# A change to a kernel

A Trainium2 kernel in Tile for eight cores. Each change is traced through the code before it is run; then its result is given, and at the end why.

## The inputs

From the reference program:

~~~python
D_MODEL = 1024
BATCH = 1
SEQ = 512
DEPTH = 1
DEC_BATCH = 1
DEC_SEQ = 1024
PAST_LEN = 128
HEAD_DIM = 64
N_HEADS_DIL = 8
DIL_WIDTH = N_HEADS_DIL * HEAD_DIM
N_HEADS_GLA = 4
GLA_DK = 64
GLA_DV = 128
GLA_KEY_WIDTH = N_HEADS_GLA * GLA_DK
GLA_WIDTH = N_HEADS_GLA * GLA_DV
GLA_RANK = 16
GLA_TAU = 16.0
GLA_CHUNK = 64
DILATED_PATTERNS = ((128, 1), (512, 4), (2048, 16))
ROT_DIM = HEAD_DIM // 4
ROPE_THETA = 500000.0
D_FF = ((8 * D_MODEL // 3 + 255) // 256) * 256
EPS = 1e-6
NEG_INF = -1e30
PROJ_SPLITS = (DIL_WIDTH, DIL_WIDTH, DIL_WIDTH, GLA_KEY_WIDTH, GLA_KEY_WIDTH, GLA_WIDTH, GLA_WIDTH, 2 * GLA_RANK)
PROJ_WIDTH = sum(PROJ_SPLITS)
PROJ_OFFSETS = tuple(int(o) for o in np.cumsum(PROJ_SPLITS)[:-1])
kernel_name = "hybrid_gla_dilated_encoder"
_drawn_inputs = setup_float32
def setup_float32(seed: int = 0) -> dict:
    key = jax.random.key(0)
    ks = jax.random.split(key, 16)
    f32 = jnp.float32
    nrm = lambda k, shape, scale: jax.random.normal(k, shape, f32) * scale
    gain = lambda k, n: jnp.ones((DEPTH, n), f32) + nrm(k, (DEPTH, n), 0.02)
    return {
        "x_prompt": nrm(ks[0], (BATCH, SEQ, D_MODEL), 1.0),
        "x_sample": nrm(ks[1], (DEC_BATCH, DEC_SEQ, D_MODEL), 1.0),
        "g_mix": gain(ks[2], D_MODEL),
        "w_in": nrm(ks[3], (DEPTH, D_MODEL, PROJ_WIDTH), D_MODEL ** -0.5),
        "w_gate_f": nrm(ks[4], (DEPTH, GLA_RANK, GLA_KEY_WIDTH), GLA_RANK ** -0.5),
        "b_gate_f": nrm(ks[5], (DEPTH, GLA_KEY_WIDTH), 0.1),
        "w_gate_b": nrm(ks[6], (DEPTH, GLA_RANK, GLA_KEY_WIDTH), GLA_RANK ** -0.5),
        "b_gate_b": nrm(ks[7], (DEPTH, GLA_KEY_WIDTH), 0.1),
        "g_gla": gain(ks[8], GLA_DV),
        "w_out": nrm(ks[9], (DEPTH, D_MODEL, D_MODEL), D_MODEL ** -0.5),
        "g_ffn": gain(ks[10], D_MODEL),
        "w_ffn_gate": nrm(ks[11], (DEPTH, D_MODEL, D_FF), D_MODEL ** -0.5),
        "w_ffn_up": nrm(ks[12], (DEPTH, D_MODEL, D_FF), D_MODEL ** -0.5),
        "w_ffn_down": nrm(ks[13], (DEPTH, D_FF, D_MODEL), D_FF ** -0.5),
        "g_final": jnp.ones((D_MODEL,), f32) + nrm(ks[14], (D_MODEL,), 0.02),
    }
def setup_float32(seed=0):
    import zlib
    import numpy as np
    out = dict(_drawn_inputs(seed))
    spreads = {}
    factors = {'g_mix': 3.054,
     'b_gate_f': 3.951,
     'b_gate_b': 4.172,
     'g_gla': 6.339,
     'g_ffn': 4.206,
     'g_final': 2.873}
    for name, (base, spread) in spreads.items():
        noise = np.random.default_rng([zlib.crc32(name.encode()), seed]).standard_normal(out[name].shape)
        drawn = base * np.exp(spread * noise) if base else spread * noise
        out[name] = __import__('jax').numpy.asarray(drawn.astype(out[name].dtype))
    for name, factor in factors.items():
        out[name] = (out[name] * factor).astype(out[name].dtype)
    return out
def setup_inputs():
    return {k: jnp.asarray(v).astype(jnp.bfloat16) for k, v in setup_float32(0).items()}
~~~

## The kernel

This version passes the check below. Parts that the changes do not touch are left out, as marked.

~~~python
import numpy as np
import ml_dtypes
from concourse import mybir
import concourse.bass as bass
bf = mybir.dt.bfloat16
f32 = mybir.dt.float32
AF = mybir.ActivationFunctionType
ALU = mybir.AluOpType
# ... lines 9 to 15 stand in the diff
NM = 22
EPS = 1e-6
def input_shard_spec():
    return {}
def _consts():
    b16 = ml_dtypes.bfloat16
    p = np.arange(128)
    tok = 4 * (p % 32) + p // 32
# ... lines 24 to 35 left out
    ident = np.eye(128)
# ... lines 37 to 40 left out
    ind = np.stack([(s < 64) / 16.0, (s >= 64) / 16.0], 1)
# ... lines 42 to 63 left out
def kernel(tc, ins, outs):
# ... lines 65 to 71 left out
    def mm(out, lhsT, rhs, key=None, start=True, stop=True):
        i = nc.tensor.matmul(out, lhsT, rhs, start=start, stop=stop, skip_group_check=True)
        if key is not None:
            k = id(key)
            if k in last_mm and last_mm[k][0] is key:
                tc.add_manual_dep(
                    i.ins, last_mm[k][1].ins.name,
                    mybir.DependencyInfo(mybir.DependencyClass.NoSync, mybir.DependencyReason.DATA),
                    reason="bank order",
                )
            last_mm[k] = (key, i)
        return i
    from contextlib import ExitStack
    es = ExitStack()
    wp = es.enter_context(tc.sbuf_pool(name="wp", bufs=1))
    xp_ = es.enter_context(tc.sbuf_pool(name="xp", bufs=1))
    mp = es.enter_context(tc.sbuf_pool(name="mp", bufs=1))
    rp = es.enter_context(tc.sbuf_pool(name="rp", bufs=2))
    class Region:
        def __init__(self, lo, hi):
            self.at, self.hi = lo, hi
            self.tags = {}
        def tile(self, shape, dt, name, tag=None):
            n = 1
            for x in shape[1:]:
                n *= x
            n = (n * mybir.dt.size(dt) + 31) // 32 * 32
            tag = tag or name
            if tag not in self.tags:
                self.tags[tag] = (self.at, n)
                self.at += n
                assert self.at <= self.hi, (name, self.at, self.hi)
            o, cap = self.tags[tag]
            assert n <= cap, (name, n, cap)
# ... lines 106 to 119 stand in the diff
    mask = wp.tile([128, 1248], bf, name="mask")
    cs = wp.tile([128, 12, 2, 8], f32, name="cs")
    off = [0]
    def nxt(n):
        a = cst[:, off[0]:off[0] + n]
        off[0] += n
        return a
    ident, aident, trif, trib = nxt(128), nxt(128), nxt(128), nxt(128)
    ind, mF, mB, pmsum, ones = nxt(2), nxt(64), nxt(64), nxt(128), nxt(2)
    selr, p64x2, pgs, pgp = nxt(128), nxt(128), nxt(128), nxt(64)
    xT = B0.tile([128, 8, 1536], bf, name="xT")
    win = B0.tile([128, 8, NCOL], bf, name="win")
    wo = wp.tile([128, 8, 1024], bf, name="wo")
    wgate = wp.tile([33, 128], bf, name="wgate")
    gmrow = wp.tile([8, 128], bf, name="gmrow")
    gm = wp.tile([128, 8], f32, name="gm")
    gm32 = wp.tile([128, 8], f32, name="gm32")
    glrT2 = [C0.tile([33, 512], bf, name=f"glrT{i}") for i in range(2)]
# ... lines 138 to 146 left out
    nc.sync.dma_start(out=win[:, :, 384:416], in_=wi[:, :, 3072:3104])
    for i, o in enumerate(offs):
        nc.sync.dma_start(out=win[:, :, i * 64:(i + 1) * 64], in_=wi[:, :, bass.ds(o, 64)])
    nc.gpsimd.memset(wgate[:], 0.0)
    nc.sync.dma_start(out=wgate[0:16, 0:64], in_=ins["w_gate_f"][0][:, bass.ds(h * 64, 64)])
    nc.sync.dma_start(out=wgate[16:32, 64:128], in_=ins["w_gate_b"][0][:, bass.ds(h * 64, 64)])
    nc.sync.dma_start(out=wgate[32:33, 0:64], in_=ins["b_gate_f"][:, bass.ds(h * 64, 64)])
    nc.sync.dma_start(out=wgate[32:33, 64:128], in_=ins["b_gate_b"][:, bass.ds(h * 64, 64)])
    nc.scalar.dma_start(out=mask[:], in_=mask_d[:, :])
    for t in range(4):
        nc.sync.dma_start_transpose(
            out=xT[:, :, 512 + t * 256:512 + (t + 1) * 256], in_=ins["x_sample"][0, t * 256:(t + 1) * 256, :])
    mhalf = wp.tile([128, 1], f32, name="mhalf")
    nc.gpsimd.memset(mhalf[:], -0.5)
    epsb = wp.tile([128, 2], f32, name="epsb")
    nc.gpsimd.memset(epsb[:, 0:1], 1024.0 * EPS)
    nc.gpsimd.memset(epsb[:, 1:2], float(np.log(0.125)))
    for i in range(2):
        nc.gpsimd.memset(glrT2[i][32:33, :], 1.0)
    gps = tpt([128, 8])
    nc.tensor.transpose(gps[:], gmrow[:], ident[0:8, 0:8])
    nc.vector.tensor_scalar(gm[:], gps[:], 32.0, None, op0=ALU.mult)
    nc.vector.tensor_copy(gm32[:], gps[:])
    def scale_win():
        for k in range(8):
            if k % 3 == 0:
                nc.scalar.activation(win[:, k, :], win[:, k, :], AF.Copy, scale=gm[:, k:k + 1])
            else:
                nc.vector.tensor_scalar(win[:, k, :], win[:, k, :], gm[:, k:k + 1], None, op0=ALU.mult)
    def rsqrt(out, in_, scale, bias):
        nc.vector.tensor_scalar(out, in_, scale, bias, op0=ALU.mult, op1=ALU.add)
        n, w = out.shape
# ... lines 179 to 184 stand in the diff
        s.i, s.nm, s.NT, s.base, s.S, s.L = si, nm, NT, base, NT * 128, NT * 32
# ... lines 186 to 191 stand in the diff
                                 qT=([64, NT, 4, 32], 0), kT=([64, s.S], 0), vr=([128, NT // 4, 4, 64], 0)).items():
            setattr(s, a, C0.tile(shp, bf, name=a + nm))
        s.dec = mp.tile([128, s.C], f32, name="dec" + nm)
        s.oall = mp.tile([s.T, 8, 128], bf, name="oall" + nm, tag="oall" + nm)
        s.orecv = mp.tile([s.T, 2, 8, 64], bf, name="orecv" + nm)
        s.gvz = (D0 if si == 0 else mp).tile([128, NT, 2, 64], bf, name="gvz" + nm)
        s.vB = mp.tile([128, NT, 64], bf, name="vB" + nm)
        nc.gpsimd.memset(s.gvz[:], 0.0)
        nc.gpsimd.memset(s.vB[0:64, NT - 1, :], 0.0)
        nc.gpsimd.memset(s.vB[64:128, 0, :], 0.0)
    C0.tags["U"] = (C0.at, 4096)
    C0.at += 4096
    C0.tags["og"] = C0.tags["U"]
    C0.tags["tB"] = (C0.at, 1024)
# ... lines 206 to 244 stand in the diff
        for t in range(4):
            nc.tensor.transpose(tp[:, t, :], pj[:, g * 4 + t, 384:416], ident)
        nc.vector.tensor_copy(glrT[0:32, :], tp[:].rearrange("p a b -> p (a b)"))
        u = big()
        for t in range(4):
            mm(u[:, t * 128:(t + 1) * 128], glrT[:, t * 128:(t + 1) * 128], wgate[:])
        ab = rp.tile([128, 512], f32, name="ab", tag="f512", bufs=1)
        la = C0.tile([128, 4, 2, 64], bf, name=f"la{nm}{g}", tag=f"la{gi % 2}")
        nc.scalar.activation(ab[:], u[:], AF.Abs)
        nc.scalar.activation(ab[:], ab[:], AF.Exp, scale=-1.0)
# ... lines 255 to 296 stand in the diff
        for n in range(C):
            for d in range(2):
                t, c = n // 2, n % 2
                j = n if d == 0 else C - 1 - n
                mm(s.kv[j // 8][d * 64:(d + 1) * 64, j % 8, :], s.kin[:, t, d, :], s.gvz[:, t, c, :])
        U = C0.tile([128, C, 64], f32, name="U" + s.nm, tag="U")
        nc.vector.tensor_copy(U[:, 0, :], s.kv[0][:, 0, :])
        for i in range(1, C - 1):
            nc.vector.scalar_tensor_tensor(U[:, i, :], U[:, i - 1, :], s.dec[:, i - 1:i], s.kv[i // 8][:, i % 8, :],
                                           op0=ALU.mult, op1=ALU.add)
        nc.vector.tensor_tensor(s.Sb[:, 0:C - 1, :], U[:, 0:C - 1, :],
                                s.dec[:, 0:C - 1].unsqueeze(2).to_broadcast([128, C - 1, 64]), op=ALU.mult)
    def gla_att(s):
        nm, NT = s.nm, s.NT
        a = [big([128, NT, 64]) for _ in range(2)]
        for t in range(NT):
            for c in range(2):
                for d in range(2):
                    dr = slice(d * 64, (d + 1) * 64)
                    mm(a[d][c * 64:(c + 1) * 64, t, :], s.KT[dr, t, c * 64:(c + 1) * 64], s.QT[dr, t, c, :])
        tB = C0.tile([128, NT, 64], bf, name="tB" + nm, tag="tB")
        nc.vector.tensor_tensor(s.Am[:], a[0][:], mF.unsqueeze(1).to_broadcast([128, NT, 64]), op=ALU.mult)
        nc.vector.tensor_tensor(tB[:], a[1][:], mB.unsqueeze(1).to_broadcast([128, NT, 64]), op=ALU.mult)
# ... lines 320 to 326 stand in the diff
                cr = slice(c * 64, (c + 1) * 64)
                am = (s.Am[cr, t, :], s.pj[cr, t, 320:384])
                lo, hi = [], []
                (lo if c == 0 else hi).append(am)
                if n > 0:
                    lo.append((s.QT[0:64, t, c, :], s.Sb[0:64, n - 1, :]))
                if n < C - 1:
                    hi.append((s.QT[64:128, t, c, :], s.Sb[64:128, C - 2 - n, :]))
                for o, lst in ((o0, lo), (o1, hi)):
                    for i, (l, r) in enumerate(lst):
                        mm(o[cr, t, :], l, r, key=o, start=(t == 0 and i == 0), stop=(i == len(lst) - 1))
        og = C0.tile([128, s.NT, 64], f32, name="og" + s.nm, tag="og")
        nc.scalar.activation(og[:], o0[:], AF.Copy)
        if s.i == 1:
            nc.vector.tensor_tensor(s.oall[:, :, 64:128], o1[:], og[:], op=ALU.add)
        else:
            ov = s.oall[:].rearrange("p (t h) f -> p t h f", h=2)
            for c in range(2):
                for hh in range(2):
                    q = slice(c * 64 + hh * 32, c * 64 + hh * 32 + 32)
                    nc.vector.tensor_tensor(ov[c * 32:(c + 1) * 32, :, hh, 64:128], o1[q], og[q], op=ALU.add)
    def dil_pre(s, g):
        nm, pj = s.nm, s.pj
        gs = slice(g * 4, g * 4 + 4)
        qk = pj[:, gs, 0:128].rearrange("p t (a c) -> p t a c", a=2)
        x1, x2 = qk[:, :, :, 0:8], qk[:, :, :, 8:16]
        ti = s.base // 128 + g * 4
        co = cs[:, ti:ti + 4, 0, :].unsqueeze(2).to_broadcast([128, 4, 2, 8])
        sn = cs[:, ti:ti + 4, 1, :].unsqueeze(2).to_broadcast([128, 4, 2, 8])
        r = [D0.tile([128, 4, 2, 8], f32, name=f"r{i}{nm}{g}", tag=f"r{i}") for i in range(4)]
        nc.vector.tensor_tensor(r[0][:], x1, co, op=ALU.mult)
        nc.vector.tensor_tensor(r[1][:], x2, sn, op=ALU.mult)
        nc.gpsimd.tensor_tensor(r[2][:], x1, sn, op=ALU.mult)
        nc.gpsimd.tensor_tensor(r[3][:], x2, co, op=ALU.mult)
        nc.vector.tensor_tensor(x1, r[0][:], r[1][:], op=ALU.subtract)
        nc.gpsimd.tensor_tensor(x2, r[2][:], r[3][:], op=ALU.add)
# ... lines 363 to 371 stand in the diff
        nc.scalar.activation(s.vr[:, g], vps[:], AF.Copy)
    def dil(s, t):
        NT, L, nm, pj, qT, kT, vr = s.NT, s.L, s.nm, s.pj, s.qT, s.kT, s.vr
        W = 256 + L
        kTr = kT[:].rearrange("p (l r) -> p r l", r=4)
        sp = big()
        v = 1 if t == 0 else (2 if t == NT - 1 else 0)
        mm(sp[:, 0:256], aident, mask[:, v * 256:(v + 1) * 256], key=sp, start=True, stop=False)
        m0 = 768 + 224 - 32 * t
        mm(sp[:, 256:W], aident, mask[:, m0:m0 + L], key=sp, start=False, stop=False)
        qt = qT[:, t].rearrange("p r l -> p (r l)")
        mm(sp[:, 0:128], qt, kT[:, t * 128:(t + 1) * 128], key=sp, start=False, stop=False)
        if t + 1 < NT:
            mm(sp[:, 128:192], qt, kT[:, (t + 1) * 128:(t + 1) * 128 + 64], key=sp, start=False, stop=False)
        if t > 0:
            mm(sp[:, 192:256], qt, kT[:, t * 128 - 64:t * 128], key=sp, start=False, stop=False)
        for r in range(4):
            mm(sp[r * 32:(r + 1) * 32, 256:W], qT[:, t, r, :], kTr[:, r, :], key=sp, start=False, stop=True)
# ... lines 390 to 398 stand in the diff
            nc.tensor.transpose(tp[:, b, :], P[:, b * 128:(b + 1) * 128], ident)
        PT = D0.tile([128, 4, 128], bf, name=f"PT{nm}{t}", tag=f"PT{t % 2}")
        if t % 2 == 0:
            nc.vector.tensor_copy(PT[:, 0:nb], tp[:, 0:nb])
# ... lines 403 to 414 stand in the diff
        else:
            for hh in range(2):
                q = slice(hh * 64, (hh + 1) * 64)
# ... lines 418 to 424 stand in the diff
                i.ins, stream[-3].ins.name,
                mybir.DependencyInfo(mybir.DependencyClass.Sync, mybir.DependencyReason.SCHED_ONLY),
                reason="weight stream depth",
            )
        stream.append(i)
    def load_first():
        wov = ins["w_out"][0].rearrange("(k p) c -> p k c", p=128)
        wr = wp.tile([128, 8, 512], bf, name="wr", tag="w8k")
        for a in range(2):
            wload(wr[:, 4 * a:4 * a + 4, :], wi[:, 4 * a:4 * a + 4, 2560:3072])
        for a in range(4):
            wload(wo[:, 2 * a:2 * a + 2, :], wov[:, 2 * a:2 * a + 2, :])
        return wr
    def load_up(lo, hi):
        wgv = ins["w_ffn_gate"][0].rearrange("(k p) c -> p k c", p=128)
        wuv = ins["w_ffn_up"][0].rearrange("(k p) c -> p k c", p=128)
        for a in range(lo, hi):
            sl = slice(a * 256, (a + 1) * 256)
            for lst, v, nme in ((wg, wgv, "wg"), (wu, wuv, "wu")):
                t = xp_.tile([128, 8, 256], bf, name=f"{nme}{a}", offset=(2 * a + (nme == "wu")) * 4096)
                wload(t[:], v[:, :, sl])
                lst.append(t)
    def load_down():
        wdv = ins["w_ffn_down"][0].rearrange("(m p) c -> p m c", p=128)
        for a in range(11):
            t = xp_.tile([128, 2, 1024], bf, name=f"wd{a}", offset=RC[0] + a * 4096)
            wload(t[:], wdv[:, 2 * a:2 * a + 2, :])
            wd.append(t)
# ... lines 453 to 455 left out
    for ui, nm in enumerate("pab"):
        u = Unit()
        u.i, u.nm, u.s = ui, nm, (s0 if ui == 0 else s1)
        u.o = 64 if ui == 2 else 0
        u.xown = wp.tile([128, 512], bf, name="xown" + nm)
        units.append(u)
    up_, ua, ub = units
    def own_loads():
        xp = ins["x_prompt"][0].rearrange("(s1 l s2 r) d -> s1 s2 r l d", s1=4, l=32, s2=2, r=2)
        xs = ins["x_sample"][0].rearrange("(s l hf r) d -> s hf r l d", s=8, l=32, hf=2, r=2)
        for u in units:
            for hh in range(2):
# ... lines 468 to 483 stand in the diff
        ss = mp.tile([128, 1], f32, name=nm + u.nm)
        nc.scalar.activation(junk[:], src, AF.Square, accum_out=ss[:])
        rst = mp.tile([128, 1], f32, name="r" + nm + u.nm)
# ... lines 487 to 493 stand in the diff
        return rst
    def rproj(s, us, wr, gg):
        T = s.T
        hT = mp.tile([128, 8, T], bf, name="hxT" + s.nm, tag="fm" + s.nm)
        for u in us:
# ... lines 499 to 515 stand in the diff
        nc.scalar.activation(e[0:T], ps[0:T], AF.Tanh, scale=0.5)
        s.rs = mp.tile([T, 4, 128], bf, name="rs" + s.nm)
        nc.vector.scalar_tensor_tensor(e[0:T], e[0:T], 1.0, ps[0:T], op0=ALU.add, op1=ALU.mult)
        nc.vector.scalar_tensor_tensor(s.rs[:], e[0:T].rearrange("p (a b) -> p a b", a=4), 0.5,
                                       gg[0:T].unsqueeze(1).to_broadcast([T, 4, 128]), op0=ALU.mult, op1=ALU.mult)
    def a2a(s):
        with tc.collective(replica_groups=GROUPS, shared_outs=[s.orecv[:]], sems=1) as cc:
            (r,) = cc.sems
            inc = cc.remote_dma_broadcast_einops(s.orecv[:], s.oall[:], remote_sem=r, rearrange="R p S (a d) -> S p a R d", sizes={"a": 2})
# ... lines 525 to 530 left out
    def outproj_pre(s):
        T = s.T
        og = s.orecv[:, 1].rearrange("p (h a) d -> p h a d", a=2)
        sq = rp.tile([128, 4, 2, 64], f32, name="sqo", tag="f512", bufs=1)
        nc.vector.tensor_tensor(sq[0:T], og, og, op=ALU.mult)
        st = mp.tile([T, 4], f32, name="sto" + s.nm)
        nc.vector.tensor_reduce(st[:], sq[0:T], axis=AX.XY, op=ALU.add)
        rsqrt(st[:], st[:], 1.0 / 128.0, EPS)
        on = s.rs[:].rearrange("p h (a d) -> p h a d", a=2)
        rv = on
# ... lines 541 to 557 stand in the diff
                   key=ps, start=(k == 0), stop=(k == K - 1))
        nc.vector.tensor_tensor(out[:], ps[:], res[:], op=ALU.add)
    def outproj(u, gf):
        u.x2 = mp.tile([128, 512], f32, name="x2p") if u.i == 0 else D1.tile([128, 512], f32, name="x2" + u.nm)
        mat(u, u.s.oT, lambda k, hh: wo[:, k, hh * 512:(hh + 1) * 512], 8, u.xown, u.x2)
# ... lines 563 to 569 stand in the diff
            u.s.h2T = mp.tile([128, 8, u.s.T], bf, name="h2T" + u.s.nm, tag="oall" + u.s.nm)
        nc.vector.tensor_copy(u.s.h2T[:, :, u.o:u.o + 64].rearrange("p (a j) t -> p j a t", a=2), tp[:])
    def ffn_up(s):
        T = s.T
        s.hid = (mp if s.i == 0 else D1).tile([128, NM, T], bf, name="hid" + s.nm)
# ... lines 575 to 581 stand in the diff
                    for k in range(8):
                        mm(ps[:, gi, i, :], w[mi // 2][:, k, (mi % 2) * 128:(mi % 2) * 128 + 128], s.h2T[:, k, :],
                           key=ps, start=(i == 0 and gi == 0 and k == 0), stop=(k == 7))
            e = rp.tile([128, per, T], f32, name="eg", tag="eg")
            g = ps[:, 0, 0:n, :]
            u = ps[:, 1, 0:n, :]
            nc.scalar.activation(e[:, 0:n], g, AF.Tanh, scale=0.5)
            nc.vector.scalar_tensor_tensor(e[:, 0:n], e[:, 0:n], 1.0, g, op0=ALU.add, op1=ALU.mult)
            nc.vector.scalar_tensor_tensor(s.hid[:, m0:m0 + n, :], e[:, 0:n], 0.5, u, op0=ALU.mult, op1=ALU.mult)
    def final(u, gfin, every):
        mat(u, u.s.hid, lambda k, hh: wd[k // 2][:, k % 2, hh * 512:(hh + 1) * 512], NM, u.x2, u.x2)
        r3 = rowstat(u.x2[:], u, "s3")
        u.y = mp.tile([128, 512], bf, name="y" + u.nm, tag="tok" + u.nm)
        nc.vector.scalar_tensor_tensor(u.y[:], u.x2[:], r3[:], gfin[:], op0=ALU.mult, op1=ALU.mult)
        gather(u, every)
        if u.i == 0:
            op = outs[0][0].rearrange("(s1 l s2 r) d -> r l s1 s2 d", s1=4, l=32, s2=2, r=2)
        else:
            op = outs[1][0].rearrange("(s l hf r) d -> hf r l s d", s=8, l=32, hf=2, r=2)[u.i - 1]
        for hh in range(2):
            for r in range(2):
                q = hh * 64 + r * 32
                eng = nc.sync if r == 0 else nc.scalar
                if u.i:
                    eng.dma_start(out=op[r, :, :, hh * 512:(hh + 1) * 512], in_=every[q:q + 32])
                else:
                    for s2 in range(2):
                        eng.dma_start(out=op[r, :, :, s2, hh * 512:(hh + 1) * 512],
                                      in_=every[q:q + 32].rearrange("p (a b) d -> p b a d", b=2)[:, s2])
    def shift_v(s):
# ... lines 612 to 644 stand in the diff
    rproj(s1, units[1:], wr, gg)
    ffn_up(s0)
# ... lines 647 to 657 stand in the diff
~~~

## The check

Each version is built for the chip and then run in the instruction-level simulator with its race detector on. The run must end, and the outputs must be finite and agree with the reference within bounds. A version can fail by a data race, a semaphore race, a deadlock, NaN or inf, wrong values, a read of memory that it has not written, or a refusal by the build. The simulator fills memory that was never written with NaN and refuses most reads of bytes that still belong to an earlier tile. Tile gives a tile its slot at its first write; tiles of one tag take their slots in the order in which the code first writes them, while other ready work may be reordered; a deadlock over slots is found when the kernel is built.

## Change 1, to the kernel above

~~~diff
--- before.py
+++ after.py
@@ -9,7 +9,7 @@
 AX = mybir.AxisListType
 GROUPS = [list(range(8))]
 ALPHA = 201.0 / 256.0
-LN2B = 8 * 226.0 / 256.0
+LN2B = 226.0 / 256.0
 NEG = -1e30
 NCOL = 416
 DFF = 2816
@@ -106,14 +106,18 @@
             return xp_.tile(list(shape), dt, name=name, offset=o)
     RA, RB, RC, RD = (0, 57344), (57344, 90112), (90112, 135168), (135168, 145408)
     B0, C0, D0, D1 = Region(*RB), Region(*RC), Region(*RD), Region(*RD)
-    pb = es.enter_context(tc.psum_pool(name="pb", bufs=4))
-    pt = es.enter_context(tc.psum_pool(name="pt", bufs=2))
-    pa = es.enter_context(tc.psum_pool(name="pa", bufs=2))
+    pb = es.enter_context(tc.psum_pool(name="pb", bufs=3))
+    pf = es.enter_context(tc.psum_pool(name="pf", bufs=2))
+    pt = es.enter_context(tc.psum_pool(name="pt", bufs=4))
+    pa = es.enter_context(tc.psum_pool(name="pa", bufs=4))
+    okey = Region(0, 0)
     def big(shape=(128, 512), dt=f32):
         return pb.tile(list(shape), dt, name="big", tag="big")
+    def fb(shape=(128, 512), dt=f32):
+        return pf.tile(list(shape), dt, name="fb", tag="fb")
     def tpt(shape, dt=bf):
         return pt.tile(list(shape), dt, name="tp", tag="tp")
-    def acc(shape=(128, 512), dt=f32):
+    def acc(shape=(128, 64), dt=f32):
         return pa.tile(list(shape), dt, name="acc", tag="acc")
     nc.scalar.preload_act_table_set("natural_log_exp_and_others")
     cst = wp.tile([128, cst_np.shape[1]], bf, name="cst")
@@ -179,6 +183,10 @@
         nc.gpsimd.tensor_tensor(out, out, mhalf[0:n, 0:1].to_broadcast([n, w]), op=ALU.pow)
     class Seg:
         pass
+    D0.tags["dg"] = (D0.at, 2048)
+    for i in range(2):
+        D0.tags[f"P{i}"] = (D0.at, 1024)
+        D0.at += 1024
     segs = []
     for si, (nm, NT, base) in enumerate((("p", 4, 0), ("s", 8, 512))):
         s = Seg()
@@ -186,6 +194,8 @@
         s.T = 64 if si == 0 else 128
         s.C = NT * 2
         s.G = NT // 4
+        s.rstd = []
+        s.la = []
         segs.append(s)
         for a, (shp, tn) in dict(pj=([128, NT, NCOL], 0), QT=([128, NT, 2, 64], 0), KT=([128, NT, 128], 0),
                                  kin=([128, NT, 2, 64], 0), Am=([128, NT, 64], 0), Sb=([128, s.C, 64], 0),
@@ -206,39 +216,34 @@
     C0.at += 1024
     s0, s1 = segs
     gcount = [0]
-    def phase1(s, g):
-        base, nm, pj = s.base, s.nm, s.pj
-        ssp = acc([128, 4])
-        gi = gcount[0]
-        gcount[0] += 1
-        sq = xp_.tile([128, 8, 512], bf, name=f"sq{gi}", offset=32768 + 8192 * gi)
-        xs = xT[:, :, base + g * 512: base + (g + 1) * 512]
+    def gram(s, g):
+        base = s.base
+        ps = big([128, 4, 128])
         for t in range(4):
-            q = slice(t * 128, (t + 1) * 128)
-            nc.scalar.activation(sq[:, 0:3, q], xs[:, 0:3, q], AF.Square)
-            nc.vector.tensor_tensor(sq[:, 3:7, q], xs[:, 3:7, q], xs[:, 3:7, q], op=ALU.mult)
-            nc.gpsimd.tensor_tensor(sq[:, 7:8, q], xs[:, 7:8, q], xs[:, 7:8, q], op=ALU.mult)
+            q = slice(base + (g * 4 + t) * 128, base + (g * 4 + t + 1) * 128)
             for k in range(8):
-                mm(ssp[:, t:t + 1], sq[:, k, q], ones[:, 0:1],
-                   key=ssp, start=(t == 0 and k == 0), stop=(k == 7))
-        if gi == 0:
-            scale_win()
-        rstd = mp.tile([128, 4], f32, name="rstd" + nm + str(g))
-        nc.scalar.activation(rstd[:], ssp[:], AF.Ln, bias=epsb[:, 0:1])
+                mm(ps[:, t, :], xT[:, k, q], xT[:, k, q], key=ps, start=(t == 0 and k == 0), stop=(k == 7))
+        dg = D0.tile([128, 4, 128], f32, name=f"dg{s.nm}{g}", tag="dg")
+        ss = mp.tile([128, 4], f32, name=f"ss{s.nm}{g}")
+        nc.vector.tensor_tensor(dg[:], ps[:], ident.unsqueeze(1).to_broadcast([128, 4, 128]), op=ALU.mult)
+        nc.vector.tensor_reduce(ss[:], dg[:], axis=AX.X, op=ALU.add)
+        rstd = mp.tile([128, 4], f32, name="rstd" + s.nm + str(g))
+        nc.scalar.activation(rstd[:], ss[:], AF.Ln, bias=epsb[:, 0:1])
         nc.scalar.activation(rstd[:], rstd[:], AF.Exp, scale=-0.5)
-        for tt in range(4):
-            t = g * 4 + tt
-            ps = big()
-            for k in range(8):
-                mm(ps[:, :NCOL], xT[:, k, base + t * 128: base + (t + 1) * 128], win[:, k, :],
-                   start=(k == 0), stop=(k == 7))
-            if t % 2 == 0:
-                nc.scalar.activation(pj[:, t, :], ps[:, :NCOL], AF.Copy, scale=rstd[:, tt:tt + 1])
-            else:
-                nc.vector.tensor_scalar(pj[:, t, :], ps[:, :NCOL], rstd[:, tt:tt + 1], None, op0=ALU.mult)
-    def gate(s, g):
-        nm, pj, C = s.nm, s.pj, s.C
-        gs = slice(g * 4, g * 4 + 4)
+        s.rstd.append(rstd)
+    def proj(s, t):
+        base, pj = s.base, s.pj
+        ps = big()
+        for k in range(8):
+            mm(ps[:, :NCOL], xT[:, k, base + t * 128: base + (t + 1) * 128], win[:, k, :],
+               start=(k == 0), stop=(k == 7))
+        r = s.rstd[t // 4][:, t % 4:t % 4 + 1]
+        if t % 2 == 0:
+            nc.scalar.activation(pj[:, t, :], ps[:, :NCOL], AF.Copy, scale=r)
+        else:
+            nc.vector.tensor_scalar(pj[:, t, :], ps[:, :NCOL], r, None, op0=ALU.mult)
+    def gateA(s, g):
+        nm, pj = s.nm, s.pj
         gi = g + s.i
         glrT = glrT2[gi % 2]
         tp = tpt([32, 4, 128])
@@ -255,42 +260,46 @@
         nc.scalar.activation(ab[:], ab[:], AF.Ln, bias=1.0)
         nc.vector.scalar_tensor_tensor(la[:].rearrange("p a b c -> p (a b c)"), u[:], 0.0, ab[:],
                                        op0=ALU.min, op1=ALU.subtract)
+        s.la.append(la)
+    def decay(s):
+        dps = big([128, s.C])
+        for tt in range(s.NT):
+            la, t = s.la[tt // 4], tt % 4
+            for c in range(2):
+                mm(dps[0:64, 2 * tt + c:2 * tt + c + 1], la[:, t, 0, :], ind[:, c:c + 1])
+                j = s.C - 1 - (2 * tt + c)
+                mm(dps[64:128, j:j + 1], la[:, t, 1, :], ind[:, c:c + 1])
+        nc.scalar.activation(s.dec[:], dps[:], AF.Exp)
+    def gateB(s, g):
+        nm, pj, la = s.nm, s.pj, s.la[g]
+        gs = slice(g * 4, g * 4 + 4)
+        gi = g + s.i
         bps = big([128, 4, 2, 64])
         for t in range(4):
             for d, m1 in enumerate((trif, trib)):
                 mm(bps[:, t, d, :], m1, la[:, t, d, :])
-        if g == 0:
-            s.dps = acc([128, C])
-        fd = g == 0
-        for t in range(4):
-            tt = g * 4 + t
-            for c in range(2):
-                mm(s.dps[0:64, 2 * tt + c:2 * tt + c + 1], la[:, t, 0, :], ind[:, c:c + 1], key=s.dps, start=fd)
-                j = C - 1 - (2 * tt + c)
-                mm(s.dps[64:128, j:j + 1], la[:, t, 1, :], ind[:, c:c + 1], key=s.dps, start=fd)
-                fd = False
         eb = D0.tile([128, 4, 2, 64], bf, name="eb" + nm + str(g), tag=f"eb{gi % 2}")
         en = D0.tile([128, 4, 2, 64], bf, name="en" + nm + str(g), tag=f"en{gi % 2}")
         nc.scalar.activation(en[:], bps[:], AF.Exp, scale=-1.0)
         nc.scalar.activation(eb[:], bps[:], AF.Exp, bias=epsb[:, 1:2])
-        if g == s.G - 1:
-            nc.scalar.activation(s.dec[:], s.dps[:], AF.Exp)
         gq = pj[:, gs, 128:192].unsqueeze(2).to_broadcast([128, 4, 2, 64])
         gk = pj[:, gs, 192:256].unsqueeze(2).to_broadcast([128, 4, 2, 64])
         qin = C0.tile([128, 4, 2, 64], bf, name=f"qin{nm}{g}", tag=f"qin{gi % 2}")
         nc.vector.tensor_tensor(s.kin[:, gs], gk, en[:], op=ALU.mult)
         nc.vector.tensor_tensor(qin[:], gq, eb[:], op=ALU.mult)
-        tq = tpt([128, 2, 4, 128])
-        for t in range(4):
-            nc.tensor.transpose(tq[:, 0, t, :], qin[:, t].rearrange("p a b -> p (a b)"), ident)
-            nc.tensor.transpose(tq[:, 1, t, :], s.kin[:, g * 4 + t].rearrange("p a b -> p (a b)"), ident)
         for c in range(2):
             cr = slice(c * 64, (c + 1) * 64)
             nc.gpsimd.tensor_copy(s.gvz[cr, gs, c, :], pj[cr, gs, 320:384])
-        nc.scalar.activation(s.KT[:, gs, :], tq[:, 1], AF.Copy)
-        nc.vector.tensor_copy(
-            s.QT[:, gs].rearrange("p t c (r l) -> p (t c) r l", r=4),
-            tq[:, 0].rearrange("p t (c l r) -> p (t c) r l", c=2, r=4))
+        for i, (src, dst) in enumerate(((qin, s.QT), (s.kin[:, gs], s.KT))):
+            tq = tpt([128, 4, 128])
+            for t in range(4):
+                nc.tensor.transpose(tq[:, t, :], src[:, t].rearrange("p a b -> p (a b)"), ident)
+            if i == 1:
+                nc.scalar.activation(dst[:, gs, :], tq[:], AF.Copy)
+            else:
+                nc.vector.tensor_copy(
+                    dst[:, gs].rearrange("p t c (r l) -> p (t c) r l", r=4),
+                    tq[:].rearrange("p t (c l r) -> p (t c) r l", c=2, r=4))
     def gla_kv(s):
         C = s.C
         s.kv = [big([128, 8, 64]) for _ in range(C // 8)]
@@ -320,7 +329,7 @@
         nc.vector.tensor_tensor(s.Am[:], s.Am[:], tB[:], op=ALU.add)
     def gla_out(s):
         C = s.C
-        o0, o1 = acc([128, s.NT, 64]), acc([128, s.NT, 64])
+        o0, o1 = big([128, s.NT, 64]), big([128, s.NT, 64])
         for t in range(s.NT):
             for c in range(2):
                 n = 2 * t + c
@@ -363,9 +372,9 @@
         tq = tpt([128, 4, 128])
         for t in range(4):
             nc.tensor.transpose(tq[:, t, :], pj[:, g * 4 + t, 0:128], ident)
-        nc.vector.tensor_copy(s.qT[:, gs], tq[0:64].rearrange("p t (l r) -> p t r l", r=4))
+        nc.vector.tensor_scalar(s.qT[:, gs], tq[0:64].rearrange("p t (l r) -> p t r l", r=4), 0.125, None, op0=ALU.mult)
         nc.scalar.activation(s.kT[:, g * 512:(g + 1) * 512], tq[64:128].rearrange("p a b -> p (a b)"), AF.Copy)
-        vps = acc([128, 4, 64])
+        vps = tpt([128, 4, 64], f32)
         for t in range(4):
             for r_ in range(4):
                 mm(vps[t * 32:(t + 1) * 32, r_, :], selr[:, r_ * 32:(r_ + 1) * 32], pj[:, g * 4 + t, 256:320])
@@ -390,9 +399,8 @@
         mx = rp.tile([128, 1], f32, name="mx")
         rs = rp.tile([128, 1], f32, name="rs")
         P = D0.tile([128, 512], bf, name=f"P{nm}{t}", tag=f"P{t % 2}")
-        nc.vector.tensor_reduce(mx[:], sp[:, 0:W], axis=AX.X, op=ALU.max)
-        nc.vector.tensor_scalar(mx[:], mx[:], -0.125, None, op0=ALU.mult)
-        nc.scalar.activation(P[:, 0:W], sp[:, 0:W], AF.Exp, bias=mx[:], scale=0.125, accum_out=rs[:])
+        nc.vector.tensor_reduce(mx[:], sp[:, 0:W], axis=AX.X, op=ALU.max, negate=True)
+        nc.scalar.activation(P[:, 0:W], sp[:, 0:W], AF.Exp, bias=mx[:], accum_out=rs[:])
         tp = tpt([128, 4, 128])
         nb = W // 128
         for b in range(nb):
@@ -403,12 +411,12 @@
         else:
             nc.scalar.activation(PT[:, 0:nb], tp[:, 0:nb], AF.Copy)
         o = acc([128, 64])
-        mm(o[:], PT[:, 0, :], pj[:, t, 256:320], key=o, start=True, stop=False)
-        mm(o[:], PT[:, 1, :], s.vB[:, t, :], key=o, start=False, stop=False)
+        mm(o[:], PT[:, 0, :], pj[:, t, 256:320], key=okey, start=True, stop=False)
+        mm(o[:], PT[:, 1, :], s.vB[:, t, :], key=okey, start=False, stop=False)
         for b in range(L // 128):
             for r in range(4):
                 mm(o[r * 32:(r + 1) * 32, :], PT[:, 2 + b, r * 32:(r + 1) * 32], vr[:, b, r, :],
-                   key=o, start=False, stop=(b == L // 128 - 1))
+                   key=okey, start=False, stop=(b == L // 128 - 1))
         nc.vector.reciprocal(rs[:], rs[:])
         if s.i == 1:
             nc.vector.tensor_scalar(s.oall[:, t, 0:64], o[:], rs[:], None, op0=ALU.mult)
@@ -418,7 +426,11 @@
                 nc.vector.tensor_scalar(s.oall[:, 2 * t + hh, 0:64], o[q], rs[q], None, op0=ALU.mult)
     wg, wu, wd = [], [], []
     stream = []
+    small = []
     def wload(out, in_):
+        for f in small[:2]:
+            f()
+        del small[:2]
         i = nc.sync.dma_start(out=out, in_=in_)
         if len(stream) >= 3:
             tc.add_manual_dep(
@@ -468,16 +480,16 @@
                 for r in range(2):
                     src = (xp[bass.ds(pid // 2, 1), bass.ds(pid % 2, 1), r, :, hh * 512:(hh + 1) * 512] if u.i == 0
                            else xs[bass.ds(pid, 1), u.i - 1:u.i, r, :, hh * 512:(hh + 1) * 512])
-                    nc.sync.dma_start(out=u.xown[hh * 64 + r * 32: hh * 64 + r * 32 + 32, :],
-                                      in_=src.rearrange("a b l d -> (a b l) d"))
+                    small.append(lambda o=u.xown[hh * 64 + r * 32: hh * 64 + r * 32 + 32, :],
+                                 i=src.rearrange("a b l d -> (a b l) d"): nc.sync.dma_start(out=o, in_=i))
         gg = wp.tile([128, 128], bf, name="gg")
-        nc.sync.dma_start(out=gg[:], in_=ins["g_gla"][0].unsqueeze(0).to_broadcast([128, 128]))
+        small.append(lambda: nc.sync.dma_start(out=gg[:], in_=ins["g_gla"][0].unsqueeze(0).to_broadcast([128, 128])))
         return gg
     def gain(src, nme):
         g = wp.tile([128, 512], bf, name=nme)
         for hh in range(2):
-            nc.sync.dma_start(out=g[hh * 64:(hh + 1) * 64],
-                              in_=src[hh * 512:(hh + 1) * 512].unsqueeze(0).to_broadcast([64, 512]))
+            small.append(lambda hh=hh: nc.sync.dma_start(
+                out=g[hh * 64:(hh + 1) * 64], in_=src[hh * 512:(hh + 1) * 512].unsqueeze(0).to_broadcast([64, 512])))
         return g
     def rowstat(src, u, nm):
         junk = mp.tile([128, 512], bf, name="junk" + nm + u.nm, tag="tok" + u.nm)
@@ -487,7 +499,7 @@
         hi = mp.tile([128, 2], bf, name="h" + nm + u.nm)
         nc.vector.tensor_copy(hi[:, 0:1], ss[:])
         nc.vector.tensor_tensor(hi[:, 1:2], ss[:], hi[:, 0:1], op=ALU.subtract)
-        st = acc([128, 1])
+        st = fb([128, 1])
         mm(st[:], pmsum, hi[:, 0:1], key=st, start=True, stop=False)
         mm(st[:], pmsum, hi[:, 1:2], key=st, start=False, stop=True)
         rsqrt(rst[:], st[:], 1.0 / 1024.0, EPS)
@@ -499,17 +511,19 @@
             r0 = rowstat(u.xown[:], u, "sx")
             hx = mp.tile([128, 512], bf, name="hx" + u.nm, tag="tok" + u.nm)
             nc.vector.tensor_scalar(hx[:], u.xown[:], r0[:], None, op0=ALU.mult)
-            tp = acc([128, 4, 2, 64])
+            tp = fb([128, 4, 2, 64])
             for j in range(4):
                 mm(tp[:, j].rearrange("p a b -> p (a b)"), hx[:, j * 128:(j + 1) * 128], p64x2)
             for a in range(2):
                 if s.i == 0:
-                    nc.vector.tensor_copy(hT[:, a * 4:a * 4 + 4, :], tp[:, :, a, :])
+                    nc.vector.tensor_tensor(hT[:, a * 4:a * 4 + 4, :], tp[:, :, a, :],
+                                            gm32[:, a * 4:a * 4 + 4].unsqueeze(2).to_broadcast([128, 4, 64]), op=ALU.mult)
                 else:
-                    nc.vector.tensor_copy(
+                    nc.vector.tensor_tensor(
                         hT[:, a * 4:a * 4 + 4, :].rearrange("p j (c h q) -> p j c h q", c=2, h=2)[:, :, :, u.i - 1, :],
-                        tp[:, :, a, :].rearrange("p j (c q) -> p j c q", c=2))
-        ps = big()
+                        tp[:, :, a, :].rearrange("p j (c q) -> p j c q", c=2),
+                        gm32[:, a * 4:a * 4 + 4].unsqueeze(2).unsqueeze(3).to_broadcast([128, 4, 2, 32]), op=ALU.mult)
+        ps = fb()
         for k in range(8):
             mm(ps[0:T, :], hT[:, k, :], wr[:, k, :], start=(k == 0), stop=(k == 7))
         e = rp.tile([128, 512], f32, name="er", tag="f512", bufs=1)
@@ -541,17 +555,17 @@
         for hh in range(4):
             nc.vector.scalar_tensor_tensor(on[:, hh], og[:, hh], st[:, hh:hh + 1], rv[:, hh], op0=ALU.mult, op1=ALU.mult)
         s.oT = mp.tile([128, 8, T], bf, name="oT" + s.nm, tag="fm" + s.nm)
-        tp = tpt([128, 4, T])
+        tp = fb([128, 4, T], bf)
         for j in range(4):
             nc.tensor.transpose(tp[:, j, :], s.orecv[:, 0, 2 * j:2 * j + 2, :].rearrange("p a d -> p (a d)"), ident[0:T, 0:T])
         nc.scalar.activation(s.oT[:, 0:4], tp[:], AF.Copy)
-        tg = acc([128, 4, T])
+        tg = fb([128, 4, T])
         perm = pgp[0:64, :] if s.i == 0 else pgs
         for j in range(4):
             mm(tg[:, j, :], on[:, j].rearrange("p a d -> p (a d)"), perm)
         nc.vector.tensor_copy(s.oT[:, 4:8], tg[:])
     def mat(u, lT, w, K, res, out):
-        ps = acc()
+        ps = fb()
         for k in range(K):
             for hh in range(2):
                 mm(ps[hh * 64:(hh + 1) * 64, :], lT[:, k, u.o:u.o + 64], w(k, hh),
@@ -563,7 +577,7 @@
         r2 = rowstat(u.x2[:], u, "s2")
         h2 = mp.tile([128, 512], bf, name="h2" + u.nm, tag="tok" + u.nm)
         nc.vector.scalar_tensor_tensor(h2[:], u.x2[:], r2[:], gf[:], op0=ALU.mult, op1=ALU.mult)
-        tp = tpt([128, 4, 2, 64])
+        tp = fb([128, 4, 2, 64], bf)
         for j in range(4):
             nc.tensor.transpose(tp[:, j].rearrange("p a b -> p (a b)"), h2[:, j * 128:(j + 1) * 128], ident)
         if not hasattr(u.s, "h2T"):
@@ -575,7 +589,7 @@
         per = 4 if s.i == 0 else 2
         for m0 in range(0, NM, per):
             n = min(per, NM - m0)
-            ps = big([128, 2, per, T])
+            ps = (fb if s.i == 0 else big)([128, 2, per, T])
             for i in range(n):
                 mi = m0 + i
                 for gi, w in enumerate((wg, wu)):
@@ -612,33 +626,59 @@
         NT = s.NT
         nc.gpsimd.tensor_copy(s.vB[0:64, 0:NT - 1, :], s.pj[0:64, 1:NT, 256:320])
         nc.gpsimd.tensor_copy(s.vB[64:128, 1:NT, :], s.pj[64:128, 0:NT - 1, 256:320])
-    def mixer(s, pre):
-        for g in range(s.G):
-            if pre or g:
-                phase1(s, g)
-            gate(s, g)
-            dil_pre(s, g)
-            if pre and g == s.G - 1:
-                load_up(5, 11)
-        shift_v(s)
-        gla_kv(s)
-        gla_att(s)
-        gla_out(s)
-        for t in range(s.NT):
-            dil(s, t)
-    phase1(s0, 0)
-    wr = load_first()
+    gram(s0, 0)
+    scale_win()
+    for t in range(4):
+        proj(s0, t)
+    gateA(s0, 0)
+    dil_pre(s0, 0)
     gg = own_loads()
     gf = gain(ins["g_ffn"][0], "gf")
-    load_up(0, 5)
-    mixer(s0, False)
+    gfin = gain(ins["g_final"][:], "gfin")
+    gram(s1, 0)
+    proj(s1, 0)
+    wr = load_first()
+    load_up(0, 7)
+    proj(s1, 1)
+    gateB(s0, 0)
+    decay(s0)
+    shift_v(s0)
+    dil(s0, 0)
+    proj(s1, 2)
+    dil(s0, 1)
+    proj(s1, 3)
+    gla_kv(s0)
+    gateA(s1, 0)
+    dil(s0, 2)
+    gla_att(s0)
+    gram(s1, 1)
+    dil(s0, 3)
+    gla_out(s0)
     a2a(s0)
-    for k in range(8):
-        nc.gpsimd.tensor_scalar(wr[:, k, :], wr[:, k, :], gm32[:, k:k + 1], None, op0=ALU.mult)
-    mixer(s1, True)
+    proj(s1, 4)
+    proj(s1, 5)
+    dil_pre(s1, 0)
+    proj(s1, 6)
+    proj(s1, 7)
+    load_up(7, 11)
+    gateA(s1, 1)
+    gateB(s1, 0)
+    dil_pre(s1, 1)
+    shift_v(s1)
+    dil(s1, 0)
+    gateB(s1, 1)
+    decay(s1)
+    dil(s1, 1)
+    gla_kv(s1)
+    dil(s1, 2)
+    gla_att(s1)
+    dil(s1, 3)
+    dil(s1, 4)
+    gla_out(s1)
+    for t in range(5, 8):
+        dil(s1, t)
     a2a(s1)
     load_down()
-    gfin = gain(ins["g_final"][:], "gfin")
     rproj(s0, units[:1], wr, gg)
     outproj_pre(s0)
     outproj(up_, gf)
@@ -647,11 +687,11 @@
     outproj_pre(s1)
     outproj(ua, gf)
     outproj(ub, gf)
+    ffn_up(s1)
     ev = [wp.tile([128, 8, 512], bf, name="ev0", tag="w8k")]
-    final(up_, gfin, ev[0])
-    ffn_up(s1)
     for i in range(2):
         ev.append(xp_.tile([128, 8, 512], bf, name=f"ev{i + 1}", offset=8192 * i))
+    final(up_, gfin, ev[0])
     final(ua, gfin, ev[1])
     final(ub, gfin, ev[2])
     es.close()
~~~

### Trace

1. Hunks in order.
   - `LN2B` is divided by 8.
   - The PSUM pools become pb 3, pf 2, pt 4, pa 4. `okey` and `fb` are new and `acc` defaults to [128,64].
   - D0 gets tag "dg" laid over P0 and P1. Each segment gets lists `rstd` and `la`.
   - `phase1` is split into `gram` and `proj`, and `gate` into `gateA`, `decay` and `gateB`.
   - `gla_out` takes two bigs.
   - q is scaled by 0.125 in `dil_pre`, and vps moves to pt.
   - The softmax uses `negate=True`, and the o matmuls use `okey`.
   - Small DMAs are queued in `small` and emitted by `wload`.
   - The tail moves to `fb`, and `gm32` moves from wr to hT.
   - The mixers are interleaved, and `final(up_)` follows `ffn_up(s1)`.

2. Softmax scaling. Earlier: exp(0.125·(mask + qk) − 0.125·max). Now: exp(mask' + (q/8)k − max). 201/256 · 226/256 = 0.6931, which is ln 2, so without the outer 0.125 the constant must lose its 8, and it does. The lines that build the mask from it are left out. NEG stays hugely negative. Multiplying bf16 q by 0.125 is exact, and `qT` is read only in `dil`. `negate=True` leaves −max in `mx`, which the activation takes as its bias. The values agree.

3. Gram. `ps` is [128,4,128] f32 = 2048 bytes, one bank. Only t=0,k=0 has start, which clears the bank's bits. At t=1,k=0 the bits of columns 128..255 are clear, so the matmul overwrites, and k=1..7 add; t=3 is the same. The Trainium skill's PSUM page gives this as the legal idiom for groups on disjoint columns, and `key=ps` holds the order. The diagonal is Σx² per token; `ps` times `ident` into `dg`, then a reduce over X gives [128,4]. One input is in PSUM and one in SBUF, legal for VectorE. Ln with bias 1024·EPS, then Exp(−0.5), is the old formula. No drift here.

4. Space in D0, limit 10240. P0+P1 (dg) 2048, gvz of s0 1024, eb and en 4·1024 = 4096, r0..r3 4·256 = 1024, PT 2·1024 = 2048. The sum is 10240, exactly the end, and no more than before since P0 and P1 already existed. `assert self.at <= self.hi` accepts equality.

5. Can dg and P deadlock? dg needs a finished gram bank and is freed by its reduce. P needs sp and is freed by its transposes into tp. Neither release waits for the other tile, so either order ends.

6. Lifetimes of `la`. s0 g0 uses la0, s1 g0 la1, s1 g1 la0. `gateB(s0, 0)` and `decay(s0)` read la0 before `gateA(s1, 1)` writes it again; `decay(s1)` reads la1 and the new la0, with no third la after that. glrT0 is likewise reused after s0's reads.

7. Decay. Each column is one start matmul with no partner to add, so clearing bits loses nothing. t=0,c=0 writes rows 0–63 column 0 and rows 64–127 column C−1; the last trip mirrors it. All columns are written before Exp. `s.dec` is set before `gla_kv` in both segments.

8. Order of producers. `proj(s1,0..3)` use `s.rstd[0]`. `gram(s1, 1)` precedes `proj(s1, 4)`, which uses `s.rstd[1]`. `dil_pre(s1,0)` comes after proj 3, `gateA(s1,1)` after proj 7. `dil(s1,0)` reads all of kT and vr, after both `dil_pre` calls and `shift_v(s1)`. `gla_kv(s1)` follows both `gateB` calls. Both a2a calls follow all writes of oall. Nothing is read early.

9. Weights over xT and win. `load_up(0, 7)` ends at 14·4096 = 57344, the end of RA, where sq no longer lives. `load_up(7, 11)` covers 57344..90112, where xT and win sit; it comes after `proj(s1, 7)`, the last reader. ev1 and ev2 lie over early gate and up weights, and their first write comes after `ffn_up(s1)`, as before.

10. Deferred DMAs. There are 12 xown + 1 gg + 2 gf + 2 gfin = 17. Six wloads in `load_first` emit 12, and the first three of `load_up(0,7)` emit the other 5. All precede `rproj`. Loop variables are bound by defaults (`o=`, `i=`, `hh=hh`); `g`, `src` and `gg` belong to their call. No unwritten read.

11. gm32. hT chunk a·4+j takes gm32 column a·4+j, and k indexes wr rows the same way, so moving the factor from wr to hT is algebraically the same. The broadcasts are [128,4,64] and [128,4,2,32], equal to the outputs.

12. Slots of big, three. kv(s1) takes two, gla_att two, gla_out two, sp one. Tags are filled in code order, and each tile is freed by work that needs only earlier tiles. fb with two: st, tp, ps and tg are each freed within their step. The ffn tiles are 2·4·64·4 = 2048 and 2·2·128·4 = 2048 bytes. No cycle.

13. PSUM total. By tile count 3+2+4+4 = 13, more than eight banks if each tile is padded to a bank. By bytes: pb 6144, pf 4096, pt 4·1024 = 4096 (tq is split to 1024; vps is 4·64·4 = 1024), pa 4·256 = 1024; the sum is 15360 of 16384, with pools starting at 0, 6144, 10240 and 14336, all bank starts. Does the build pad each slot or pack them? No printed line decides it. The sizes and the shared `okey` only make sense with packing; padding would mean a refusal.

14. If packed, four o tiles share a bank. Does one group's start clear another's open bits? `key=okey` chains every o matmul across tiles, so group t ends before group t+1 starts. Finished data survives, since start clears bits only. In pt's two banks, transposes and vps never accumulate. The clearing is closed by `okey`.

15. If packed, PE may write one tile while VectorE or ScalarE reads its neighbour in the same bank. The PSUM page calls this a collision. The ordering would have to come from Tile's bank-level dependencies; no explicit line in the kernel orders neighbouring tiles.

16. Weighing. Arithmetic, aliases, lifetimes and deferred loads close. The remaining risks are a refusal for PSUM space, then a bank conflict between packed neighbours. Neither is shown by a printed line, and the byte layout fits eight banks exactly. The riskiest new access is the o group in a shared bank, closed for accumulation by `key=okey`. The forecast is a pass, with real doubt over the PSUM allocation.

Verdict before the run: it passes the check (chance of passing: 60 in 100).

### Result

The version was refused by the build.

~~~text
ValueError: Not enough space for pool "pt" with 8 kb per partition, max_allocated=0 in MemoryType.PSUM. There was 3 banks left
Pool allocated at kernel.py:128
~~~

## Trying a fix

Step 13's padding case holds: pool "pt" asks for 8 kb, four whole banks, while `pb` and `pf` leave "3 banks left" of eight. `pa`, not yet reached, wants four more. `pt` and `pa` together must fit three banks: two for transposes and `vps`, one for `o`.

~~~diff
--- before.py
+++ after.py
@@ -109,6 +109,6 @@
     pb = es.enter_context(tc.psum_pool(name="pb", bufs=3))
     pf = es.enter_context(tc.psum_pool(name="pf", bufs=2))
-    pt = es.enter_context(tc.psum_pool(name="pt", bufs=4))
-    pa = es.enter_context(tc.psum_pool(name="pa", bufs=4))
+    pt = es.enter_context(tc.psum_pool(name="pt", bufs=2))
+    pa = es.enter_context(tc.psum_pool(name="pa", bufs=1))
     okey = Region(0, 0)
     def big(shape=(128, 512), dt=f32):
~~~

The pools now take 3 + 2 + 2 + 1 = 8 banks. In code order each `tp` tile is copied out before the next one is written, and each `o` is read before the next `dil` writes its own, so two slots and one slot cannot close a cycle. Every tile has its own bank, which also removes the doubt of step 15. What remains is a fault that the refusal hid, such as an argument form in the new code. Chance of passing: 82 in 100.

The patched version passed the check.

The run confirms that eight banks suffice and that one `acc` and two `tp` slots close no cycle; it was not run on a chip. The patch cures the fault. It gives up the change's widening: `pt` is back at 2 and `pa` falls to 1, below the 2 before the change, so each `o` waits until the previous one is read. No further place needs mending. `okey` stays, though one `acc` slot now separates the `o` groups too.

## Why change 1 failed

The rule that decides the case is Tile's: every slot of a PSUM tag is padded to at least one bank, and the Trainium skill's PSUM page gives 8 banks of 2 KiB per partition. Smaller shapes therefore free no room: a [128,4,128] bf16 transpose tile of 1024 bytes and an `o` tile of 256 bytes each cost 2048. Before the change the pools were 4 + 2 + 2, exactly eight.

On a chip. The build refuses this version, so no program exists and nothing reaches a chip.

The trace in hindsight. Step 13 had the right count, "3+2+4+4 = 13, more than eight banks if each tile is padded to a bank", and then leaned away from it because "The sizes and the shared `okey` only make sense with packing". That inferred the builder's rule from the author's intent. Its byte sum of 15360 is correct but counts the wrong unit.

The earlier pools could not settle it: 4 + 2 + 2 filled eight banks, but the largest tile of every tag there was 2048 bytes, so bytes and banks gave the same total. Step 16 also says that the byte layout "fits eight banks exactly", although 15360 is 1024 bytes short of 16384.

Steps 14 and 15 examine the packed case, which does not arise: no two live `o` tiles could have shared a bank. In the patched version each slot is a bank of its own, so neither the clearing of bits across tiles nor a conflict between packed neighbours can occur there.

To carry over. When a change splits or resizes PSUM pools that are open at the same time and place no tile by `offset=`, count each slot of each tag as at least one whole 2 KiB bank, however few bytes the tile needs, and keep the sum at eight or fewer. Small results that are live together share a bank only when they are slices of one tile.
